# A change to a kernel

A Trainium2 kernel in raw Bass. Each change is traced through the code before it is run; then its result is given, and at the end why.

## The inputs

From the reference program:

~~~python
D_MODEL = 1024
BATCH = 1
SEQ = 256
DEPTH = 2
HEAD_DIM = 64
N_HEADS = D_MODEL // HEAD_DIM
SB_HEADS = N_HEADS // 4
DIL_HEADS = N_HEADS - SB_HEADS
DIL_PATTERNS = ((128, 1), (512, 4), (2048, 16))
DIL_GROUP_HEADS = DIL_HEADS // len(DIL_PATTERNS)
OUT_WIDTH = (SB_HEADS + DIL_GROUP_HEADS) * HEAD_DIM
BLOCK = 128
N_BUCKETS = 32
MAX_DISTANCE = 2048
D_FF = 2816
RWKV_HEAD = 64
RWKV_HEADS = D_MODEL // RWKV_HEAD
D_DECAY_LORA = 64
D_AAA_LORA = 64
D_GATE_LORA = 160
NORM_EPS = 1e-6
GN_EPS = 64e-5
NEG_INF = -1e30
N_EVEN = (DEPTH + 1) // 2
N_ODD = DEPTH // 2
D_PLE = 256
D_POOL = 512
D_CONV = D_MODEL - D_POOL
POOL_WINDOWS = (2, 4, 8, 16)
N_POOL_GROUPS = len(POOL_WINDOWS)
POOL_GROUP_DIM = D_POOL // N_POOL_GROUPS
CONV_WIDTH = 31
D_IN_PROJ = D_POOL + 2 * D_CONV
D_FF_DENSE = 2816
N_EXPERTS = 8
TOP_K = 2
D_FF_EXPERT = 3584
N_DENSE = (DEPTH + 1) // 2
N_MOE = DEPTH // 2
DEEPNORM_ALPHA = (2.0 * DEPTH) ** 0.25
DEEPNORM_BETA = (8.0 * DEPTH) ** -0.25
def setup_inputs(seed=0):
    out = dict(first_inputs(seed))
    for name, value in second_inputs(seed + 1).items():
        if name != "x":
            out[name + "_2"] = value
    return out
def setup_inputs(seed=0):
    import zlib
    import numpy as np
    out = dict(_drawn_inputs(seed))
    spreads = {}
    factors = {'attn_q_norm': 7.901,
     'attn_k_norm': 7.716,
     'rw_w1': 8.0,
     'rw_w2': 8.0,
     'rw_a2': 2.903,
     'rw_kk': 80.579,
     'rw_lnx_b': 8.0,
     'pool_scale_2': 23.347,
     'conv_b_2': 6.582,
     'conv_ln_g_2': 27.573,
     'conv_ln_b_2': 29.994}
    for name, (base, spread) in spreads.items():
        noise = np.random.default_rng([zlib.crc32(name.encode()), seed]).standard_normal(out[name].shape)
        drawn = base * np.exp(spread * noise) if base else spread * noise
        out[name] = __import__('jax').numpy.asarray(drawn.astype(out[name].dtype))
    for name, factor in factors.items():
        out[name] = (out[name] * factor).astype(out[name].dtype)
    return out
~~~

## The kernel

This version passes the check below. Parts that the changes do not touch are left out, as marked.

~~~python
from contextlib import ExitStack
import numpy as np
import concourse.bass as bass
from concourse import mybir
F32 = mybir.dt.float32
F32R = mybir.dt.float32r
ALU = mybir.AluOpType
ACT = mybir.ActivationFunctionType
AX_X = mybir.AxisListType.X
P = 128
D = 1024
T = 256
KT = D // P
TT = T // P
# ... lines 15 to 67 left out
def constant_arrays():
# ... lines 69 to 71 left out
        at = CONST_AT[name]
# ... lines 73 to 84 left out
    before = (row < col).astype(np.float32)
    stick = np.concatenate([before, np.ones((P, P), np.float32), before], axis=1)
    dil = []
    for tile in range(TT):
# ... lines 89 to 133 left out
    for layer in range(2):
# ... lines 135 to 154 left out
    def step(self, name):
        self.count += 1
        if self.counted:
            assert self.value[name] == self.count, (name, self.value[name], self.count)
        else:
            assert name not in self.value, name
            self.value[name] = self.count
        return self.semaphore, 1
    def at(self, name):
        return self.semaphore, self.value[name] if self.counted else 1
    def recount(self):
        self.count, self.counted = 0, True
class Uncounted:
    def silent(self, *args, **kwargs):
        return self
    matmul = transpose = activation = copy = mul = tensor_tensor = tensor_scalar = tensor_tensor_scan = silent
# ... lines 171 to 178 left out
class Kernel:
    def __init__(self, nc, ctx, dram, out):
# ... lines 181 to 206 left out
        self.bank = [ctx.enter_context(nc.psum_tensor(f"bank{i}", [P, 512], F32)) for i in range(8)]
# ... lines 208 to 215 left out
        self.moe_landed, self.out_written = sem("moe_tables_landed"), sem("out_written")
        self.src_hi, self.src = track("source_hi_ready"), track("source_ready")
        self.all_src_hi, self.all_src = track("all_source_hi_ready"), track("all_source_ready")
        self.x_added, self.x_normed = track("x_added"), track("x_normed")
# ... lines 220 to 233 left out
        self.ple_act, self.ple_dve = track("gate_scalar_done"), track("gate_vector_done")
# ... lines 235 to 239 left out
        self.store_mm, self.store_act = track("turned_out"), track("copied_out")
# ... lines 241 to 244 left out
        self.half = {(*stream[n][:2], s): j for j, (n, s) in enumerate(self.halves)}
# ... lines 246 to 252 left out
        self.slot, self.landing, self.before = [], [], []
# ... lines 254 to 272 left out
        at = CONST_AT[name]
# ... lines 274 to 279 left out
        at = slice((j % HALVES) * HALF, (j % HALVES + 1) * HALF)
# ... lines 281 to 283 left out
def blk(tile, k, w=T):
    return tile[:, k * w:(k + 1) * w]
# ... lines 286 to 291 left out
        before = [j for j, (m, _) in enumerate(k.halves) if m < n]
# ... lines 293 to 298 left out
def split_hi(k, name, i, part=None):
    for j in ahead(k, name, i, part, k.hi_done):
# ... lines 301 to 304 left out
        k.act.copy(k.weights(j)[0], raw_half(k, j)).then_inc(k.w_hi_ready, 1)
# ... lines 306 to 317 left out
def mm3(k, dst, w, at, src, src_at, start, stop, shared, moving_weights=False):
    for i, (a, b) in enumerate(((0, 0), (0, 1), (1, 0))):
        lhsT, rhs = (src[b][:, src_at], w[a][:, at]) if moving_weights else (w[a][:, at], src[b][:, src_at])
        ins = mm(k, dst, lhsT, rhs, start and i == 0, stop and i == 2, shared)
    return ins
def source_hi(k, fill, i, piece, width=T, src_hi=None):
    src_hi = src_hi or k.src_hi
    k.act.copy(blk(k.source[0], i, width), piece).then_inc(*src_hi.step((fill, i)))
# ... lines 326 to 339 left out
        ins = mm(k, k.bank[bank][:, 0:T], k.con("ones"), blk(k.sq, i), i == 0, i == n_k - 1)
# ... lines 341 to 357 left out
        ins = mm(k, k.bank[bank][:, 0:T], k.con("ones"), blk(z, i), i == 0, i == n_k - 1)
# ... lines 359 to 376 left out
def norm_to_x_scalar(k, f, z, gain, bias, layer):
    layer_norm_scalar(k, f, z, 4, KT)
    for i in range(KT):
        k.act.wait_ge(*k.normed.at((f, "scaled", i)))
        k.act.activation(blk(k.x, i), blk(z, i), ACT.Identity, bias=k.col(bias, layer * KT + i),
                         scale=1.0).then_inc(*k.x_normed.step((f, i)))
# ... lines 383 to 387 left out
def source_from_norm_scalar(k, fill, f, z, bias, layer, high):
    for i in range(KT):
        k.act.wait_ge(*k.normed.at((f, "scaled", i)))
        k.act.activation(high(i), blk(z, i), ACT.Identity, bias=k.col(bias, layer * KT + i),
                         scale=1.0).then_inc(*k.src_hi.step((fill, i)))
    for i in range(KT):
        k.act.activation(blk(k.x, i), blk(z, i), ACT.Identity, bias=k.col(bias, layer * KT + i),
                         scale=1.0).then_inc(*k.x_normed.step((f, i)))
def source_from_norm_vector(k, fill, z, bias, layer, high, low):
    for i in range(KT):
        k.dve.wait_ge(*k.src_hi.at((fill, i)))
        k.dve.scalar_tensor_tensor(low(i), blk(z, i), k.col(bias, layer * KT + i), high(i).bitcast(F32), ALU.add,
# ... lines 400 to 403 left out
        source_hi(k, fill, i, blk(k.x, i), src_hi=src_hi)
def split_x_vector(k, fill, src_hi=None, src=None):
    for i in range(KT):
        source_lo(k, fill, i, blk(k.x, i), src_hi=src_hi, src=src)
# ... lines 408 to 450 left out
def ffn_scalar(k, f, tr, names, first, n, late=False, scaled=False):
    product = "product" if late or scaled else "bank"
    gate_name, up_name, down_name = names
    for i in range(n):
# ... lines 455 to 458 left out
        for b in range(2):
# ... lines 460 to 472 left out
            k.act.copy(blk(k.hidden[0], j), piece).then_inc(*tr.gates.step((f, i, b, "hi")))
# ... lines 474 to 512 left out
def residual_vector(k, f, tr, names, first, n, scale):
    for c in range(KT):
        if c % 2 == 0:
            k.dve.wait_ge(*down_done(k, f, tr, names, first, n, c))
        k.dve.scalar_tensor_tensor(blk(k.x, c), k.bank[c // 2][:, (c % 2) * T:(c % 2 + 1) * T], scale, blk(k.x, c),
                                   ALU.mult, ALU.add).then_inc(*k.x_added.step((f, c)))
def deep_residual_vector(k, f, tr, names, first, n, z):
    for c in range(KT):
        if c % 2 == 0:
            k.dve.wait_ge(*down_done(k, f, tr, names, first, n, c))
        k.dve.scalar_tensor_tensor(blk(z, c), blk(k.x, c), ALPHA, k.bank[c // 2][:, (c % 2) * T:(c % 2 + 1) * T],
                                   ALU.mult, ALU.add).then_inc(*tr.hidden.step((f, "z", c)))
# ... lines 525 to 531 left out
def half_ffn_scalar(k, which, before):
    f = f"half{which}"
    for i in range(KT):
# ... lines 535 to 537 left out
        else:
            k.act.wait_ge(*k.x_added.at((before, i)))
# ... lines 540 to 554 left out
def project_tensor(k, name, i, bank, fill=None, tokens_first=False):
# ... lines 556 to 584 left out
        at = 3 * A
# ... lines 586 to 628 left out
        for slot, (j, tt) in enumerate(tasks):
            dilated_logits_tensor(k, a, j, tt, slot)
        for slot, (j, tt) in enumerate(tasks):
# ... lines 632 to 639 left out
        for slot, (j, tt) in enumerate(tasks):
# ... lines 641 to 654 left out
    rows, block, bank = slice(HEAD * (h % 2), HEAD * (h % 2) + HEAD), h // 2, k.bank[h]
# ... lines 656 to 660 left out
    bank, soft = k.bank[h], a.slot[h][:, N_LOGIT:2 * N_LOGIT]
# ... lines 662 to 667 left out
    rows, bank, wt = slice(HEAD * (h % 2), HEAD * (h % 2) + HEAD), k.bank[h], a.slot[h][:, 3 * N_LOGIT:4 * N_LOGIT]
# ... lines 669 to 685 left out
        ins = mm(k, k.bank[2 * slot + g // per_bank][:, a0:a0 + n_keys],
                 a.Q[rows, block * T + tt * P:block * T + (tt + 1) * P], a.K[rows, block * T:block * T + n_keys], True, True)
# ... lines 688 to 691 left out
def attention_scalar(k):
    a = AttentionTiles(k)
    squares_scalar(k, "attn", k.x, KT, lambda i: k.act.wait_ge(*k.x_added.at(("half0", i))))
# ... lines 695 to 698 left out
    for i in range(12):
        split_both(split_hi, k, "attn_w_in", i)
        k.act.wait_ge(*k.taken("attn_w_in", i))
        if i == 2 or i >= 9:
            block = 0 if i == 2 else i - 8
            for tt in range(TT):
                ins = k.act.copy(a.V[:, tt * D + block * T:tt * D + (block + 1) * T],
                                 k.bank[4 + i % 2][:, tt * T:(tt + 1) * T])
        else:
            ins = k.act.copy((a.Q, a.K)[i][:, 0:2 * T] if i < 2 else a.unit(i), k.bank[4 + i % 2][:, :])
# ... lines 709 to 726 left out
        if i == 4:
            for h in range(SB_HEADS):
                rows = slice(HEAD * (h % 2), HEAD * (h % 2) + HEAD)
                k.act.wait_ge(*k.at_mm.at(("stick_values", h)))
                k.act.copy(a.merged[rows, h // 2 * T:(h // 2 + 1) * T], k.bank[h][rows, 0:T])\
# ... lines 732 to 738 left out
    for j0 in (0, 2):
        tasks = [(j, tt) for j in (j0, j0 + 1) for tt in (1, 0)]
        for slot, (j, tt) in enumerate(tasks):
# ... lines 742 to 747 left out
        for slot, (j, tt) in enumerate(tasks):
            n = N_GROUPS * (tt + 1)
            pt = a.slot[slot][:, N_GROUPS * T:2 * N_GROUPS * T]
            for p0 in range(0, n, 4):
                m = min(4, n - p0)
                k.act.wait_ge(*k.at_mm.at(("turned", j, tt, p0 // 4)))
                k.act.copy(pt[:, p0 * P:(p0 + m) * P], k.bank[2 * slot + p0 // 4][:, 0:m * P])\
                    .then_inc(*k.at_act.step(("turned", j, tt, p0 // 4)))
        for slot, (j, tt) in enumerate(tasks):
# ... lines 757 to 759 left out
            k.act.copy(a.merged[rows, at:at + P], k.bank[2 * slot][rows, 0:P])\
# ... lines 761 to 766 left out
def attention_vector(k):
# ... lines 768 to 772 left out
    for i in range(12):
        split_both(split_lo, k, "attn_w_in", i)
        if i == 3:
            for h in range(SB_HEADS):
# ... lines 777 to 782 left out
                k.dve.tensor_tensor(soft, soft, absz, ALU.add).then_inc(*k.at_dve.step(("soft1", h)))
# ... lines 784 to 805 left out
    for j0 in (0, 2):
        tasks = [(j, tt) for j in (j0, j0 + 1) for tt in (1, 0)]
        for slot, (j, tt) in enumerate(tasks):
# ... lines 809 to 814 left out
            for i, a0 in enumerate(range(0, width, per_bank * n_keys)):
                n_c = min(per_bank * n_keys, width - a0)
                ins = k.dve.scalar_tensor_tensor(w4[:, a0:a0 + n_c], k.bank[2 * slot + i][:, 0:n_c], SCALE,
                                                 a.bias[:, off + a0:off + a0 + n_c], ALU.mult, ALU.add)
# ... lines 819 to 824 left out
        for slot, (j, tt) in enumerate(tasks):
# ... lines 826 to 837 left out
    for c in range(KT):
        if c == 0:
            k.dve.wait_ge(*k.taken("attn_w_out", 1))
        k.dve.scalar_tensor_tensor(blk(k.x, c), k.bank[c // 2][:, (c % 2) * T:(c % 2 + 1) * T], 1.0, blk(k.x, c),
                                   ALU.mult, ALU.add).then_inc(*k.x_added.step(("attn", c)))
def attention_gpsimd(k):
# ... lines 844 to 849 left out
    for j in range(GROUP_HEADS):
        ins = k.pool.tensor_tensor(a.bias[:, j * w3:(j + 1) * w3], a.bias[:, j * w3:(j + 1) * w3], a.dmask, ALU.add)
# ... lines 852 to 865 left out
        at = 9 * A + 4 * T
# ... lines 867 to 886 left out
    bank = k.bank[4 + q % 4]
    for j in range(2):
        for kt in range(KT):
# ... lines 890 to 897 left out
        ins = mm(k, k.bank[u][:, j * T:(j + 1) * T], k.con("head_ones"), blk(src, 2 * u + j), True, True)
# ... lines 899 to 903 left out
def turn_values_tensor(k, t, u, q):
    k.pe.wait_ge(*k.rw_act.at(q - 4))
    k.pe.wait_ge(*k.rw_act.at(values_at("project", u)))
    for j in range(2):
        for s in range(TT):
# ... lines 909 to 919 left out
        for kt in range(KT):
# ... lines 921 to 972 left out
    for kt in range(0, KT, PAIRS):
# ... lines 974 to 985 left out
        for kt in blocks:
# ... lines 987 to 991 left out
def rwkv_scalar(k):
    t = RwkvTiles(k)
    squares_scalar(k, "rwkv", k.x, KT, lambda i: k.act.wait_ge(*k.x_added.at(("half2", i))))
# ... lines 995 to 1011 left out
    for u in range(4):
        k.act.wait_ge(*k.raw_taken.at(("rw_wk", u)))
        k.act.copy(unit_of(t.kx, u), k.bank[4 + q % 4][:, :]).then_inc(*k.rw_act.step(q))
# ... lines 1015 to 1026 left out
    for u in range(4):
        k.act.wait_ge(*k.raw_taken.at(("rw_wr", u)))
        k.act.copy(unit_of(t.r, u), k.bank[4 + q % 4][:, :]).then_inc(*k.rw_act.step(q))
# ... lines 1030 to 1033 left out
    for c in range(0, KT, 2):
        k.act.wait_ge(*(k.raw_taken.at(("gate_out", 0)) if c == KT - 2 else k.rw_mm.at(("out", q))))
        k.act.copy(t.g[:, c * T:(c + 2) * T], k.bank[4 + q % 4][:, :]).then_inc(*k.rw_act.step(q))
        q += 1
    for what, u in VALUES:
        k.act.wait_ge(*(k.raw_taken.at(("rw_wv", u)) if what == "project" else k.rw_mm.at(("values", u))))
        k.act.copy(unit_of(t.v if what == "project" else t.VN, u), k.bank[4 + q % 4][:, :]).then_inc(*k.rw_act.step(q))
        q += 1
    k.act.wait_ge(*k.rw_act.at(q - 1))
    for kt in range(0, KT, PAIRS):
# ... lines 1044 to 1048 left out
def rwkv_vector(k):
# ... lines 1050 to 1058 left out
    def mixed(which, i):
        for kt in range(KT):
            dve.scalar_tensor_tensor(blk(t.xm[i], kt), blk(t.xx, kt), k.col("rw_mix", which * KT + kt),
                                     blk(k.xn, kt), ALU.mult, ALU.add).then_inc(*k.rw_dve.step((which, kt)))
# ... lines 1063 to 1068 left out
    for u in range(4):
        dve.wait_ge(*k.rw_act.at(2 + u))
        for c in (2 * u, 2 * u + 1):
            ins = dve.tensor_tensor_scan(blk(t.cum, c), k.con("restart"), blk(t.ld, c), 0.0, ALU.mult, ALU.add)
# ... lines 1073 to 1077 left out
    for u in range(4):
# ... lines 1079 to 1082 left out
        for c in (2 * u, 2 * u + 1):
            ins = dve.tensor_scalar(blk(t.tmp, c), blk(t.a, c), -1.0, k.col("rw_ka", c), ALU.add, ALU.mult)
        ins.then_inc(*ve.step(("ka", u)))
        dve.wait_ge(*ve.at(("ka", u)))
        dve.scalar_tensor_tensor(unit_of(t.kx, u), unit_of(t.tmp, u), 1.0, unit_of(t.kx, u), ALU.add, ALU.mult)\
# ... lines 1088 to 1122 left out
    for kt in range(0, KT, PAIRS):
        together(*(pair_vector(k, t, kt + i, i) for i in range(PAIRS)))
    for u in range(4):
        split_lo(k, "rw_wo", u)
        k.dve.wait_ge(*k.raw_taken.at(("rw_wo", u)))
        for j in range(2):
            c = 2 * u + j
            k.dve.tensor_tensor(blk(k.x, c), blk(k.x, c), wo_bank(k, u)[:, j * T:(j + 1) * T], ALU.add)\
                .then_inc(*k.x_added.step(("rwkv", c)))
# ... lines 1132 to 1140 left out
    for kt in range(0, KT, PAIRS):
# ... lines 1142 to 1146 left out
N_MAT = 2 * TT
# ... lines 1148 to 1162 left out
        at = 4 * N_MAT * C
# ... lines 1164 to 1170 left out
        self.S = [t.states[:, (slot * 4 + i) * HEAD:(slot * 4 + i + 1) * HEAD] for i in range(4)]
# ... lines 1172 to 1175 left out
        self.masks, self.kt = t.masks, kt
# ... lines 1177 to 1184 left out
def pair_tensor(k, t, kt, slot):
# ... lines 1186 to 1191 left out
    for s in range(TT):
# ... lines 1193 to 1199 left out
    for s in range(TT):
# ... lines 1201 to 1205 left out
    for s in range(TT):
# ... lines 1207 to 1211 left out
    for li, size in enumerate(LEVELS):
# ... lines 1213 to 1226 left out
        elif 1 < li < 4:
            dst, src = (("BH", z.bt), ("KH", z.kt_))[li - 2]
            pe.wait_ge(*g.at((kt, dst)))
            for s in range(TT):
# ... lines 1231 to 1280 left out
    for s in range(TT):
# ... lines 1282 to 1293 left out
def pair_scalar(k, t, kt, slot):
# ... lines 1295 to 1301 left out
    for li, size in enumerate(LEVELS):
        act.wait_ge(*p.at((kt, "x", li)))
        act.copy(half_columns(z.X[li], size, 0), dense(b0[:, 0:N_MAT * C // 2], size)).then_inc(*a.step((kt, "X", li)))
        if 0 < li < 4:
            name, dst = (("Xs", z.Xs), ("BH", z.BH), ("KH", z.KH))[li - 1]
            act.wait_ge(*p.at((kt, name)))
            act.copy(dst, b1[:, 0:T]).then_inc(*a.step((kt, name)))
        yield
        yield
    for n in range(4):
# ... lines 1312 to 1315 left out
        act.copy(z.U[part(c), s * P:(s + 1) * P], b1[part(c), 0:P]).then_inc(*a.step((kt, "U", n)))
        yield
        if n == 0:
            act.wait_ge(*p.at((kt, "S", 1)))
            act.copy(z.S[1], b0[:, 0:HEAD]).then_inc(*a.step((kt, "S", 1)))
        if n == 3:
            act.wait_ge(*p.at((kt, "y_states")))
            act.copy(z.y, b0[:, 0:T]).then_inc(*a.step((kt, "y")))
# ... lines 1324 to 1331 left out
def pair_vector(k, t, kt, slot):
# ... lines 1333 to 1339 left out
        half = 2 * N_MAT * C
# ... lines 1341 to 1347 left out
        for to, at, mask in ((z.Ti, 0, 8), (z.TiT, P, 2)):
# ... lines 1349 to 1351 left out
    dve.tensor_tensor(mats(z.Ti), mats(z.Ti), z.mask(9), ALU.add).then_inc(*d.step((kt, "t", -1)))
    dve.tensor_tensor(mats(z.TiT), mats(z.TiT), z.mask(9), ALU.add).then_inc(*d.step((kt, "TiT")))
    yield
    earlier = finish_vector(k, t, kt - PAIRS, slot) if kt >= PAIRS else None
    for li, size in enumerate(LEVELS):
# ... lines 1357 to 1365 left out
        dve.tensor_tensor(piece, piece, dense(b1[:, 0:N_MAT * C // 2], size), ALU.add).then_inc(*d.step((kt, "tt", li)))
        if not last:
            piece = half_columns(z.Ti, size, 0)
            dve.tensor_tensor(piece, piece, dense(b0[:, 0:N_MAT * C // 2], size), ALU.add)\
                .then_inc(*d.step((kt, "t", li)))
        yield
    for n in range(4):
        s, c = divmod(n, 2)
        if n > 0:
# ... lines 1375 to 1377 left out
            for h in range(2):
                piece = mat(z.Xs, 1 - c, 2 * s + h)
                ins = dve.tensor_tensor(piece, z.b[h][part(1 - c), P:P + HEAD], piece, ALU.add)
# ... lines 1381 to 1383 left out
        if n in (1, 2):
            dve.wait_ge(*p.at((kt, "S", n + 1)))
            dve.wait_ge(*(a.at((kt, "S", 1)) if n == 1 else d.at((kt, "S", n))))
            dve.scalar_tensor_tensor(z.S[n + 1], z.S[n], z.WC[:, n:n + 1], b0[:, 0:HEAD], ALU.mult, ALU.add)\
# ... lines 1388 to 1391 left out
    for c in range(2):
        piece = z.y.rearrange("p (s c t) -> p s c t", s=TT, c=2)[:, :, c, :]
        ins = dve.tensor_tensor(piece, z.b[c][:, 0:P].rearrange("p (s t) -> p s t", s=TT), piece, ALU.add)
# ... lines 1395 to 1397 left out
    chained(dve.scalar_tensor_tensor(z.y, b0[:, 0:T], -1.0 / HEAD, z.y, ALU.mult, ALU.add), "centred")
# ... lines 1399 to 1402 left out
def finish_vector(k, t, kt, slot):
# ... lines 1404 to 1412 left out
    dve.scalar_tensor_tensor(z.y, z.y, k.col("rw_lnx_b", kt), blk(t.bonus, kt), ALU.add, ALU.add)\
# ... lines 1414 to 1441 left out
    at = ARENA - 4 * TE_TAPS * P
# ... lines 1443 to 1446 left out
        ins = k.pool.tensor_scalar(tap_matrix(k, i), k.con("ident"), k.col("conv_w_2", (layer * CONV_WIDTH + j) * 4 + g),
                                   None, ALU.mult)
# ... lines 1449 to 1451 left out
        at = 0
# ... lines 1453 to 1492 left out
        ins = mm(k, k.bank[g][:, 0:T], w[:, g * P:(g + 1) * P], t.dd[:, g, :], True, True)
# ... lines 1494 to 1508 left out
    for half in range(2):
# ... lines 1510 to 1524 left out
    j, kt = k.half["w_out_2", 4 * layer + v, s], 2 * v + s
# ... lines 1526 to 1528 left out
        ins = mm3(k, k.bank[c // 2][:, (c % 2) * T:(c % 2 + 1) * T], k.weights(j), slice(c * P, (c + 1) * P),
                  k.source, slice(kt * T, (kt + 1) * T), kt == 0 and c % 2 == 0, kt == KT - 1, True)
# ... lines 1531 to 1533 left out
def mixer_scalar(k, layer):
    t = MixerTiles(k)
    if layer == 1:
        k.act.wait_ge(*k.x_added.at((("ple", 0), KT - 1)))
    k.act.dma_start(t.inv.rearrange("p g t -> p (g t)"), k.dram["inverse_count"]).then_inc(k.inverse_landed, 16)
    split_x_scalar(k, ("mix", layer), k.x_added, "half3" if layer == 0 else ("ple", 0))
    for q, u in enumerate(IN_ORDER):
        split_both(split_hi, k, "w_in_2", 6 * layer + u)
        bank, two = k.bank[4 + q % 4], slice(2 * (u % 2) * T, 2 * (u % 2) * T + 2 * T)
        k.act.wait_ge(*k.taken("w_in_2", 6 * layer + u))
        if u < 2:
            k.act.wait_ge(*k.mix_pool.at((layer, "zeroed")))
            ins = k.act.copy(t.up[:, 2 * u:2 * u + 2, PAD_POOL:UP], bank[:, :].rearrange("p (g t) -> p g t", g=2))
        elif u < 4:
            ins = k.act.copy(t.val[:, two], bank[:, :])
# ... lines 1549 to 1563 left out
    for g in range(4):
        k.act.wait_ge(*k.mix_dve.at((layer, "scaled", g)))
        k.act.activation(blk(t.y, g), blk(t.y, g), ACT.Silu, bias=k.col("conv_ln_b_2", layer * 4 + g), scale=1.0)\
            .then_inc(*k.mix_act.step((layer, "silu", g)))
        k.act.wait_ge(*k.mix_act.at((layer, "silu", g)))
        k.act.copy(blk(k.source[0], 4 + g), blk(t.y, g)).then_inc(*k.src_hi.step((f, g)))
# ... lines 1570 to 1572 left out
    for u in range(2):
        k.act.copy(blk(k.source[0], 2 + u, 2 * T), k.bank[6 + u][:, :]).then_inc(*k.src_hi.step((("point", layer), u)))
# ... lines 1575 to 1581 left out
def taps_vector(k, t, layer):
    for pair in ((0, 1), (2, 3)):
        for j in range(TE_TAPS, CONV_WIDTH):
            for g in pair:
                y, tap = blk(t.y, g), t.vp[:, g, j:j + T]
                w = k.col("conv_w_2", (layer * CONV_WIDTH + j) * 4 + g)
                if j == TE_TAPS:
                    k.dve.wait_ge(*k.mix_dve.at((layer, "v", g)))
                    ins = k.dve.tensor_scalar(y, tap, w, k.col("conv_b_2", layer * 4 + g), ALU.mult, ALU.add)
                else:
                    k.dve.wait_ge(*k.mix_dve.at((layer, "tap", g, j - 1)))
                    ins = k.dve.scalar_tensor_tensor(y, tap, w, y, ALU.mult, ALU.add)
# ... lines 1594 to 1598 left out
def mixer_vector(k, layer):
# ... lines 1600 to 1622 left out
    for g in range(4):
        k.dve.wait_ge(*k.mix_mm.at((layer, "taps", g // 2 * 2 + 1)))
        k.dve.wait_ge(*k.mix_dve.at((layer, "tap", g, CONV_WIDTH - 1)))
        k.dve.tensor_tensor(blk(t.y, g), blk(t.y, g), k.bank[6 + g // 2][:, (g % 2) * T:(g % 2 + 1) * T], ALU.add)\
# ... lines 1627 to 1646 left out
    for c in range(KT):
        if c % 2 == 0:
            k.dve.wait_ge(*(k.mix_mm.at((layer, "out", c // 2)) if c < KT - 2 else k.taken("w_out_2", 4 * layer + 3)))
        k.dve.scalar_tensor_tensor(blk(t.z, c), blk(k.x, c), ALPHA, k.bank[c // 2][:, (c % 2) * T:(c % 2 + 1) * T],
                                   ALU.mult, ALU.add).then_inc(*k.mix_dve.step((layer, "z", c)))
    norm_to_x_vector(k, ("ln1", layer), t.z, "ln1_g_2", layer)
    if layer == 0:
        source_from_norm_vector(k, "dense", t.z, "ln1_b_2", 0, lambda i: dense_source(k, 0, i), lambda i: dense_source(k, 1, i))
def source_lo_wide(k, fill, i, at, piece):
    k.dve.wait_ge(*k.src_hi.at((fill, i)))
    k.dve.tensor_tensor(blk(k.source[1], at, 2 * T), piece, blk(k.source[0], at, 2 * T).bitcast(F32), ALU.subtract)\
        .then_inc(*k.src.step((fill, i)))
def mixer_gpsimd(k, layer):
    t = MixerTiles(k)
    if layer == 0:
        k.pool.wait_ge(*k.x_added.at(("rwkv", KT - 1)))
        taps_gpsimd(k, 0)
    else:
        k.pool.wait_ge(*k.x_added.at((("ple", 0), KT - 1)))
    for tile in (t.up, t.s_a, t.s_b):
        k.pool.memset(tile[:, :, 0:PAD_POOL], 0.0)
    k.pool.memset(t.vp[:, :, 0:PAD_CONV], 0.0).then_inc(*k.mix_pool.step((layer, "zeroed")))
    k.pool.wait_ge(*k.mix_pool.at((layer, "zeroed")))
    k.pool.wait_ge(*k.mix_act.at((layer, "in", 1)))
    cur = t.up
    for i, w in enumerate(POOL_WINDOWS):
        dst = t.sums[i]
        k.pool.tensor_tensor(dst[:, i:4, PAD_POOL:UP], cur[:, i:4, PAD_POOL:UP],
                             cur[:, i:4, PAD_POOL - w // 2:UP - w // 2], ALU.add)\
            .then_inc(*k.mix_pool.step((layer, "sum", i)))
        k.pool.wait_ge(*k.mix_pool.at((layer, "sum", i)))
        cur = dst
    k.pool.wait_ge(k.inverse_landed, 16 * (layer + 1))
    for i in range(4):
        ins = k.pool.tensor_tensor(t.dd[:, i, :], t.sums[i][:, i, PAD_POOL:UP], t.inv[:, i, :], ALU.mult)
    ins.then_inc(*k.mix_pool.step((layer, "means")))
    k.pool.wait_ge(*k.mix_pool.at((layer, "means")))
    k.pool.tensor_tensor(t.dd, t.dd, t.up[:, :, PAD_POOL:UP], ALU.subtract).then_inc(*k.mix_pool.step((layer, "dd")))
def ln_to_x_tensor(k, f, z, ready):
    layer_norm_tensor(k, f, z, 4, KT, ready)
def dense_z(k):
    return k.arena[:, 7 * KT * T:8 * KT * T]
def moe_z(k):
    return k.arena[:, 8 * KT * T:9 * KT * T]
def per_layer_tensor(k, layer):
    row_product_tensor(k, "ple_w_2", layer, k.hidden, 0, lambda s: k.pe.wait_ge(*k.src.at((("p", layer), s))), True, True)
    for u in range(4):
        project_tensor(k, "ple_gate_w_2", 4 * layer + u, 4 + u, ("ln2", layer) if u == 0 else None)
def per_layer_tiles(k):
    A = KT * T
    return k.arena[:, 0:2 * T], k.arena[:, A:2 * A], k.arena[:, 2 * A:3 * A]
def per_layer_load_scalar(k, layer):
    k.act.dma_start(per_layer_tiles(k)[0], k.dram["p_2"][layer]).then_inc(k.p_landed, 16)
def per_layer_scalar(k, layer, ready):
    pT, gate, _ = per_layer_tiles(k)
    f, z = ("ln2", layer), (dense_z, moe_z)[layer](k)
    ready()
    k.act.wait_ge(k.p_landed, 16 * (layer + 1))
    for i in range(2):
        k.act.copy(blk(k.hidden[0], i), blk(pT, i)).then_inc(*k.src_hi.step((("p", layer), i)))
    split_hi(k, "ple_w_2", layer, 0)
    layer_norm_scalar(k, f, z, 4, KT)
    source_from_norm_scalar(k, f, f, z, "ln2_b_2", layer, lambda i: blk(k.source[0], i))
    split_hi(k, "ple_w_2", layer, 1)
    for u in range(4):
        split_both(split_hi, k, "ple_gate_w_2", 4 * layer + u)
        k.act.wait_ge(*k.taken("ple_gate_w_2", 4 * layer + u))
        k.act.activation(gate[:, 2 * u * T:(2 * u + 2) * T], k.bank[4 + u][:, :], ACT.Sigmoid)\
            .then_inc(*k.ple_act.step((layer, u)))
def per_layer_vector(k, layer):
    pT, gate, prod = per_layer_tiles(k)
    f, z = ("ln2", layer), (dense_z, moe_z)[layer](k)
    for i in range(2):
        k.dve.wait_ge(*k.src_hi.at((("p", layer), i)))
        k.dve.tensor_tensor(blk(k.hidden[1], i), blk(pT, i), blk(k.hidden[0], i).bitcast(F32), ALU.subtract)\
            .then_inc(*k.src.step((("p", layer), i)))
    split_lo(k, "ple_w_2", layer, 0)
    norm_to_x_vector(k, f, z, "ln2_g_2", layer)
    source_from_norm_vector(k, f, z, "ln2_b_2", layer, lambda i: blk(k.source[0], i), lambda i: blk(k.source[1], i))
    split_lo(k, "ple_w_2", layer, 1)
    for u in range(4):
        split_both(split_lo, k, "ple_gate_w_2", 4 * layer + u)
# ... lines 1729 to 1739 stand in the diff
        A = KT * T
        self.small = k.arena[:, 4096:4096 + 2 * 64]
        table = k.arena[:, 4224:4224 + 8 * 16]
        self.chosen, self.gates, self.place = (table[:, i * 16:(i + 1) * 16] for i in range(3))
        self.most = table[:, 48:49]
        self.earlier, self.ramp = k.arena[:, 6 * A:6 * A + P], k.arena[:, 6 * A + P:6 * A + 2 * P]
        self.rows = k.arena[0:E, 0:E * P]
        self.gT, self.wide = k.arena[0:E, 1024:1024 + T], k.arena[:, 1280:1280 + E * T]
        self.x_nat = k.arena[:, 3 * A:4 * A]
        self.pick = [k.arena[:, 4 * A + i * T:4 * A + (i + 1) * T] for i in range(2)]
        self.pick_g = [k.arena[:, 4 * A + (2 + i) * T:4 * A + (3 + i) * T] for i in range(2)]
        self.back = [k.arena[:, 4 * A + (4 + i) * T:4 * A + (5 + i) * T] for i in range(2)]
        self.y_own = [k.arena[:, 5 * A + i * D:5 * A + (i + 1) * D] for i in range(2)]
        self.z = moe_z(k)
def route_tensor(k):
    t = MoeTiles(k)
    at = PARAM_AT["router_w_2"]
    for tt in range(TT):
        for kt in range(KT):
            if tt == 0:
                k.pe.wait_ge(*k.x_normed.at((("ln1", 1), kt)))
            ins = mm(k, k.bank[6][:, tt * E:(tt + 1) * E], k.x[:, kt * T + tt * P:kt * T + (tt + 1) * P],
                     k.param[:, at + kt * E:at + (kt + 1) * E], kt == 0, kt == KT - 1)
    ins.then_inc(*k.route_mm.step("logits"))
    first, second = t.chosen[:, 0:E], t.chosen[:, E:2 * E]
    ones, bank = k.con("ones"), k.bank[7]
    k.pe.wait_ge(k.moe_landed, 32)
    k.pe.wait_ge(*k.route_dve.at(("gates", 1)))
    mm(k, bank[:, 0:E], t.earlier, first, True, True)
    mm(k, bank[:, E:2 * E], ones, first, True, False)
    mm(k, bank[:, E:2 * E], t.earlier, second, False, True)
    mm(k, bank[:, 2 * E:3 * E], ones, first, True, False)
    mm(k, bank[:, 2 * E:3 * E], ones, second, False, True).then_inc(*k.route_mm.step("places"))
    k.pe.wait_ge(*k.route_dve.at("crowded"))
def route_scalar(k):
    t = MoeTiles(k)
    A = KT * T
    k.act.wait_ge(*k.x_normed.at((("ln1", 1), KT - 1)))
    k.act.dma_start(k.arena[:, 6 * A:6 * A + 2 * P], k.dram["moe_tables"]).then_inc(k.moe_landed, 16)
    k.act.dma_start(t.rows, k.dram["expert_rows"]).then_inc(k.moe_landed, 16)
    for tt in range(TT):
        dif, w2 = t.small[:, tt * 64 + 35:tt * 64 + 36], t.small[:, tt * 64 + 37:tt * 64 + 38]
        k.act.wait_ge(*k.route_dve.at(("difference", tt)))
        k.act.activation(w2, dif, ACT.Exp).then_inc(*k.route_act.step(tt))
    k.act.wait_ge(k.moe_landed, 32)
    k.act.wait_ge(*k.route_dve.at("crowded"))
def route_vector(k, tile_limit):
    t = MoeTiles(k)
    iota = k.con("iota")
    k.dve.wait_ge(*k.route_mm.at("logits"))
    for tt in range(TT):
        s = t.small[:, tt * 64:(tt + 1) * 64]
        lg, eq, o1, o2 = (s[:, i * 8:(i + 1) * 8] for i in range(4))
        m1, m2, i1, dif, w1, w2 = (s[:, 32 + i:33 + i] for i in range(6))
        here = slice(tt * E, (tt + 1) * E)
        def chained(ins, name):
            ins.then_inc(*k.route_dve.step((name, tt)))
            k.dve.wait_ge(*k.route_dve.at((name, tt)))
        chained(k.dve.tensor_copy(lg, k.bank[6][:, here]), "logits")
        for n, m, hot in ((1, m1, o1), (2, m2, o2)):
            chained(k.dve.tensor_reduce(m, lg, AX_X, ALU.max), ("max", n))
            chained(k.dve.tensor_scalar(eq, lg, m, 1e9, ALU.is_lt, ALU.mult), ("below", n))
            chained(k.dve.tensor_tensor(eq, eq, iota, ALU.add), ("order", n))
            chained(k.dve.tensor_reduce(i1, eq, AX_X, ALU.min), ("first", n))
            chained(k.dve.tensor_scalar(hot, iota, i1, None, ALU.is_equal), ("hot", n))
            chained(k.dve.scalar_tensor_tensor(lg, hot, -3e38, lg, ALU.mult, ALU.add), ("rest", n))
        k.dve.tensor_tensor(dif, m2, m1, ALU.subtract).then_inc(*k.route_dve.step(("difference", tt)))
        k.dve.wait_ge(*k.route_act.at(tt))
        chained(k.dve.tensor_scalar(w1, w2, 1.0, None, ALU.add), "w1")
        chained(k.dve.reciprocal(w1, w1), "inverse")
        chained(k.dve.tensor_tensor(w2, w2, w1, ALU.mult), "w2")
        chained(k.dve.tensor_tensor(t.chosen[:, here], o1, o2, ALU.add), "chosen")
        chained(k.dve.tensor_scalar(o1, o1, w1, None, ALU.mult), "o1")
        chained(k.dve.scalar_tensor_tensor(t.gates[:, here], o2, w2, o1, ALU.mult, ALU.add), "gates")
    k.dve.wait_ge(*k.route_mm.at("places"))
    k.dve.tensor_copy(t.place, k.bank[7][:, 0:2 * E])
    k.dve.tensor_reduce(t.most, k.bank[7][:, 2 * E:3 * E], AX_X, ALU.max).then_inc(*k.route_dve.step("most"))
    k.dve.wait_ge(*k.route_dve.at("most"))
    k.dve.tensor_scalar(k.crowded[:, :], t.most, float(tile_limit), None, ALU.is_gt).then_inc(*k.route_dve.step("crowded"))
    k.dve.wait_ge(*k.route_dve.at("crowded"))
# ... lines 1820 to 1832 left out
    before = k.hi_done, k.lo_done
# ... lines 1834 to 1841 left out
    after = k.hi_done, k.lo_done
# ... lines 1843 to 1866 left out
def all_tensor(k):
    t = MoeTiles(k)
    for tt in range(TT):
        ins = k.pe.transpose(k.bank[6][0:E, tt * P:(tt + 1) * P], t.gates[:, tt * E:(tt + 1) * E], k.con("ident"))
# ... lines 1871 to 1885 left out
def all_scalar(k):
    t = MoeTiles(k)
    k.act.wait_ge(*k.spread_mm.at("turned"))
    k.act.copy(t.gT, k.bank[6][0:E, 0:T]).then_inc(*k.spread_act.step("turned"))
    for e in range(0, E, 2):
        k.act.wait_ge(*k.spread_mm.at(e))
        k.act.copy(t.wide[:, e * T:(e + 2) * T], k.bank[4 + e // 2 % 2][:, :]).then_inc(*k.spread_act.step(e))
    split_x_scalar(k, "all", k.x_normed, ("ln1", 1), k.all_src_hi)
    n = E * EXPERT_UNITS
    tr = k.all
    for i in range(n):
        for u in (2 * i, 2 * i + 1):
            split_both(split_hi, k, EXPERT_IN, u)
        for b in range(2):
# ... lines 1900 to 1908 left out
            k.act.copy(blk(k.hidden[0], j), piece).then_inc(*tr.gates.step(("all", i, b, "hi")))
# ... lines 1910 to 1939 left out
def own_tensor(k):
# ... lines 1941 to 1950 left out
    def gather(e):
# ... lines 1952 to 1955 left out
        for half in range(2):
            bank = spare_bank(ve.at(("gathered", e, half)))
            for k4 in range(4):
                for tt in range(TT):
# ... lines 1960 to 1963 left out
        bank = spare_bank(sc.at(("back", e)))
        for tt in range(TT):
# ... lines 1966 to 1969 left out
        bank = k.bank[4 + n % 2]
# ... lines 1971 to 1983 left out
        bank = spare_bank(ve.at(("hidden", n)))
# ... lines 1985 to 2011 left out
    for tt in range(TT):
        for half in range(2):
# ... lines 2014 to 2037 left out
def own_scalar(k):
# ... lines 2039 to 2041 left out
    def gather(e, spare):
        q = e % 2
        for half in range(2):
# ... lines 2045 to 2048 left out
            k.act.copy(blk(k.source[0], 2 * q + half, 2 * T), k.bank[6 + spare % 2][:, :])\
# ... lines 2050 to 2052 left out
        k.act.copy(t.back[q], k.bank[6 + spare % 2][:, 0:T]).then_inc(*sc.step(("back", e)))
        return spare
    def turn(n, spare):
# ... lines 2056 to 2059 left out
        k.act.copy(blk(k.hidden[0], n % 2), k.bank[6 + spare % 2][:, 0:T]).then_inc(*sc.step(("hidden", n)))
        return spare
    def down(n):
        e, i = divmod(n, EXPERT_UNITS)
        split_both(split_hi, k, EXPERT_DOWN, n)
        if i == EXPERT_UNITS - 1:
# ... lines 2066 to 2068 left out
            for c in range(2):
                ins = k.act.copy(t.y_own[e % 2][:, c * 512:(c + 1) * 512], k.bank[2 * (e % 2) + c][:, :])
            ins.then_inc(*sc.step(("y", e)))
    for tt in range(TT):
        for half in range(2):
            spare += 1
            k.act.wait_ge(*mt.at(("x", tt, half)))
            k.act.copy(t.x_nat[:, tt * D + half * 512:tt * D + (half + 1) * 512], k.bank[6 + spare % 2][:, :])\
# ... lines 2077 to 2093 left out
        if i == GATHER_AT and e < E - 1:
            spare = gather(e + 1, spare)
    turn(last, spare)
    down(last)
def own_vector(k):
    t = MoeTiles(k)
    mt, sc, ve = k.own_mm, k.own_act, k.own_dve
    spare = 4
    def gather(e, spare):
        q = e % 2
        if e >= 2:
            k.dve.wait_ge(*k.taken(EXPERT_IN, 2 * (e - 1) * EXPERT_UNITS - 1))
            k.dve.wait_ge(*mt.at(("z", e - 2, 3)))
        for tt in range(TT):
            at, c = slice(tt * P, (tt + 1) * P), slice(tt * E + e, tt * E + e + 1)
            k.dve.tensor_scalar(t.pick[q][:, at], t.ramp, t.place[:, c], t.chosen[:, c], ALU.is_equal, ALU.mult)
            ins = k.dve.tensor_scalar(t.pick_g[q][:, at], t.ramp, t.place[:, c], t.gates[:, c], ALU.is_equal, ALU.mult)
        ins.then_inc(*ve.step(("pick", e)))
        for half in range(2):
            spare += 1
            at = 2 * q + half
            k.dve.wait_ge(*sc.at(("gathered", e, half)))
            k.dve.tensor_tensor(blk(k.source[1], at, 2 * T), k.bank[6 + spare % 2][:, :],
                                blk(k.source[0], at, 2 * T).bitcast(F32), ALU.subtract)\
                .then_inc(*ve.step(("gathered", e, half)))
        return spare + 1
    def turn(n, spare):
        spare += 1
        k.dve.wait_ge(*sc.at(("hidden", n)))
        k.dve.tensor_tensor(blk(k.hidden[1], n % 2), k.bank[6 + spare % 2][:, 0:T],
                            blk(k.hidden[0], n % 2).bitcast(F32), ALU.subtract).then_inc(*ve.step(("hidden", n)))
        return spare
    def scatter(e, spare):
        for u in range(4):
            spare += 1
            piece = t.z[:, 2 * u * T:(2 * u + 2) * T]
            k.dve.wait_ge(*mt.at(("z", e, u)))
            k.dve.wait_ge(*(ve.at("z") if e == 0 else ve.at(("z", e - 1, u))))
            k.dve.tensor_tensor(piece, piece, k.bank[6 + spare % 2][:, :], ALU.add).then_inc(*ve.step(("z", e, u)))
        return spare
    k.dve.wait_ge(*k.x_normed.at((("ln1", 1), KT - 1)))
    k.dve.tensor_scalar(t.z, k.x[:, :], ALPHA, None, ALU.mult).then_inc(*ve.step("z"))
    k.dve.wait_ge(k.moe_landed, 32)
    spare = gather(0, spare)
    last = E * EXPERT_UNITS - 1
    for n in range(last + 1):
        e, i = divmod(n, EXPERT_UNITS)
        split_both(split_lo, k, EXPERT_IN, 2 * n)
        if n > 0:
            spare = turn(n - 1, spare)
        split_both(split_lo, k, EXPERT_IN, 2 * n + 1)
        piece = blk(k.act_buf, n % 2)
        k.dve.wait_ge(*sc.at(("silu", n)))
        k.dve.tensor_tensor(piece, piece, k.bank[4 + n % 2][:, T:2 * T], ALU.mult).then_inc(*ve.step(("product", n)))
        if n > 0:
            split_both(split_lo, k, EXPERT_DOWN, n - 1)
        if i == 2 and e > 0:
            spare = scatter(e - 1, spare)
        if i == GATHER_AT and e < E - 1:
            spare = gather(e + 1, spare)
    spare = turn(last, spare)
    split_both(split_lo, k, EXPERT_DOWN, last)
    scatter(E - 1, spare)
    k.dve.wait_ge(*ve.at(("z", E - 1, 3)))
    k.dve.memset(t.most, 0.0).then_inc(k.moe_done, 1)
def tensor_program(k):
    half_ffn_tensor(k, 0)
    attention_tensor(k)
    half_ffn_tensor(k, 1)
    half_ffn_tensor(k, 2)
    rwkv_tensor(k)
    half_ffn_tensor(k, 3)
    mixer_tensor(k, 0)
    z = MixerTiles(k).z
    ln_to_x_tensor(k, ("ln1", 0), z, lambda c: k.pe.wait_ge(*k.mix_dve.at((0, "z", c))))
    ffn_tensor(k, "dense", k.ffn, DENSE_NAMES, 0, FFN_UNITS)
    ln_to_x_tensor(k, ("ln2", 0), dense_z(k), lambda c: k.pe.wait_ge(*k.ffn.hidden.at(("dense", "z", c))))
    per_layer_tensor(k, 0)
    mixer_tensor(k, 1)
    ln_to_x_tensor(k, ("ln1", 1), z, lambda c: k.pe.wait_ge(*k.mix_dve.at((1, "z", c))))
# ... lines 2174 to 2187 stand in the diff
    k.act.dma_start(k.param[:, :], k.dram["params"]).then_inc(k.x_landed, 16)
    k.act.dma_start(k.x[:, :], k.dram["x"]).then_inc(k.x_landed, 16)
    k.act.wait_ge(k.x_landed, 32)
    k.act.dma_start(k.const[:, :], k.dram["consts"]).then_inc(k.consts_landed, 16)
    half_ffn_scalar(k, 0, None)
    attention_scalar(k)
    half_ffn_scalar(k, 1, "attn")
    half_ffn_scalar(k, 2, "half1")
    rwkv_scalar(k)
    half_ffn_scalar(k, 3, "rwkv")
    mixer_scalar(k, 0)
    per_layer_load_scalar(k, 0)
    ffn_scalar(k, "dense", k.ffn, DENSE_NAMES, 0, FFN_UNITS)
    per_layer_scalar(k, 0, lambda: k.act.wait_ge(*k.taken(DENSE_NAMES[2], FFN_UNITS - 1)))
    mixer_scalar(k, 1)
    moe_scalar(k)
# ... lines 2204 to 2216 stand in the diff
    attention_vector(k)
    half_ffn_vector(k, 1)
    half_ffn_vector(k, 2)
    rwkv_vector(k)
    half_ffn_vector(k, 3)
    mixer_vector(k, 0)
    ffn_vector(k, "dense", k.ffn, DENSE_NAMES, 0, FFN_UNITS)
    deep_residual_vector(k, "dense", k.ffn, DENSE_NAMES, 0, FFN_UNITS, dense_z(k))
    per_layer_vector(k, 0)
    mixer_vector(k, 1)
    moe_vector(k, tile_limit)
    per_layer_vector(k, 1)
def gpsimd_program(k):
    k.pool.wait_ge(k.x_landed, 32)
    attention_gpsimd(k)
    rwkv_gpsimd(k)
    mixer_gpsimd(k, 0)
    k.pool.wait_ge(*k.x_normed.at((("ln1", 0), KT - 1)))
    taps_gpsimd(k, 1)
    mixer_gpsimd(k, 1)
    k.pool.wait_ge(k.moe_done, 1)
def sync_program(k):
    for n, (name, i, _) in enumerate(k.stream):
        if k.before[n] is not None:
            before_name, before_i, split = k.stream[k.before[n]]
            if split:
                k.sp.wait_ge(k.w_ready, k.half[before_name, before_i, 1] + 1)
            else:
                k.sp.wait_ge(*k.raw_taken.at((before_name, before_i)))
        elif n == 1:
            k.sp.wait_ge(k.x_landed, 32)
        elif n == k.first_wide:
            k.sp.wait_ge(*k.mix_mm.at((1, "taps", 3)))
        src = k.dram[name][i]
        rows, cols = src.shape
        k.sp.dma_start(k.raw_slots[k.slot[n]][0:rows, 0:cols], src).then_inc(k.slot_landed[k.slot[n]], 16)
def kernel_body(nc, dram, out, tile_limit=P):
    with ExitStack() as ctx:
        k = Kernel(nc, ctx, dram, out)
        for real in (False, True):
            k.begin(real)
            tensor_program(k)
            scalar_program(k)
            vector_program(k, tile_limit)
            gpsimd_program(k)
            sync_program(k)
def column_units(w):
    w = np.asarray(w)
    w = w.reshape(-1, KT, P, w.shape[-1] // CHUNK, CHUNK)
    return np.ascontiguousarray(w.transpose(0, 3, 2, 1, 4)).reshape(-1, P, UNIT)
def side_by_side(a, b):
    w = np.stack([column_units(a), column_units(b)], axis=1).reshape(-1, 2, P, KT, CHUNK)
    return np.ascontiguousarray(w.reshape(-1, 2, P, 2, KT // 2, CHUNK).transpose(0, 3, 2, 4, 1, 5)).reshape(-1, P, UNIT)
def row_units(w):
    w = np.asarray(w).reshape(-1, 2, P, D)
    return np.ascontiguousarray(w.transpose(0, 2, 1, 3)).reshape(-1, P, UNIT)
def token_T(a):
    f = a.shape[-1]
    return np.ascontiguousarray(a.reshape(T, f // P, P).transpose(2, 1, 0)).reshape(P, f // P * T)
def lay_out(inp):
    d = dict(constant_arrays())
    d["x"] = token_T(inp["x"].reshape(T, D))
    d["p_2"] = np.stack([token_T(inp["p_2"][i].reshape(T, -1)) for i in range(2)])
    cols = []
    for name, n in PARAMS:
        a = np.asarray(inp[name])
        if name in ("attn_q_norm", "attn_k_norm"):
            c = np.concatenate([a.reshape(HEAD, 1)] * 2, axis=0)
        elif name == "router_w_2":
            c = a.reshape(KT, P, N_EXPERTS).transpose(1, 0, 2).reshape(P, -1)
        else:
            c = a.reshape(n, P).T
        cols.append(c)
    d["params"] = np.ascontiguousarray(np.concatenate(cols, axis=1))
    for name in ("ffn_w_gate", "ffn_w_up", "attn_w_in", "rw_wr", "rw_wk", "rw_wv", "rw_wo", "w_in_2",
                 "dense_w1_2", "dense_w3_2", "ple_gate_w_2"):
        d[name] = column_units(inp[name])
    d["exp_in_2"] = side_by_side(inp["exp_w1_2"], inp["exp_w3_2"])
    for name in ("ffn_w_down", "attn_w_out", "dense_w2_2", "exp_w2_2", "ple_w_2", "w_out_2"):
        d[name] = row_units(inp[name])
# ... lines 2297 to 2309 left out
    for j in range(GROUP_HEADS):
        for tile in range(TT):
# ... lines 2312 to 2328 left out
~~~

## The check

Each version is built for the chip and then run in the instruction-level simulator with its race detector on. The run must end, and the outputs must be finite and agree with the reference within bounds. A version can fail by a data race, a semaphore race, a deadlock, NaN or inf, wrong values, a read of memory that it has not written, or a refusal by the build. The simulator fills memory that was never written with NaN and refuses most reads of bytes that still belong to an earlier tile.

## Change 1, to the kernel above

~~~diff
--- before.py
+++ after.py
@@ -1729,11 +1729,11 @@
         k.dve.wait_ge(*k.ple_act.at((layer, u)))
         k.dve.tensor_tensor(prod[:, 2 * u * T:(2 * u + 2) * T], gate[:, 2 * u * T:(2 * u + 2) * T], k.bank[u][:, :],
                             ALU.mult).then_inc(*k.ple_dve.step((layer, u)))
-    k.dve.wait_ge(*k.ple_dve.at((layer, 3)))
-    k.dve.wait_ge(*k.x_normed.at((f, KT - 1)))
-    for c in range(KT):
-        k.dve.tensor_tensor(blk(k.x, c), blk(k.x, c), blk(prod, c), ALU.add)\
-            .then_inc(*k.x_added.step((("ple", layer), c)))
+        k.dve.wait_ge(*k.ple_dve.at((layer, u)))
+        for c in (2 * u, 2 * u + 1):
+            k.dve.wait_ge(*k.x_normed.at((f, c)))
+            k.dve.tensor_tensor(blk(k.x, c), blk(k.x, c), blk(prod, c), ALU.add)\
+                .then_inc(*k.x_added.step((("ple", layer), c)))
 E = N_EXPERTS
 class MoeTiles:
     def __init__(self, k):
@@ -2174,14 +2174,13 @@
     moe_tensor(k)
     ln_to_x_tensor(k, ("ln2", 1), moe_z(k), lambda c: None)
     per_layer_tensor(k, 1)
-    for tt in range(TT):
-        for half in range(2):
+    for half in range(2):
+        for tt in range(TT):
             q = 2 * tt + half
-            if q == 0:
-                k.pe.wait_ge(*k.x_added.at((("ple", 1), KT - 1)))
+            k.pe.wait_ge(*k.x_added.at((("ple", 1), 4 * half + 3)))
             for i in range(4):
                 kt = 4 * half + i
-                ins = k.pe.transpose(k.bank[4 + q][:, i * P:(i + 1) * P], k.x[:, kt * T + tt * P:kt * T + (tt + 1) * P],
+                ins = k.pe.transpose(k.bank[4 + 2 * half + tt][:, i * P:(i + 1) * P], k.x[:, kt * T + tt * P:kt * T + (tt + 1) * P],
                                      k.con("ident"))
             ins.then_inc(*k.store_mm.step(q))
 def scalar_program(k):
@@ -2204,13 +2203,15 @@
     per_layer_load_scalar(k, 1)
     per_layer_scalar(k, 1, lambda: None)
     nat = k.arena[:, 0:TT * D]
-    for q in range(2 * TT):
-        k.act.wait_ge(*k.store_mm.at(q))
-        k.act.copy(nat[:, q * 512:(q + 1) * 512], k.bank[4 + q][:, :]).then_inc(*k.store_act.step(q))
-    k.act.wait_ge(*k.store_act.at(2 * TT - 1))
-    k.act.dma_start(k.out.rearrange("(s p) d -> p s d", p=P), nat.rearrange("p (s d) -> p s d", s=TT))\
-        .then_inc(k.out_written, 16)
-    k.act.wait_ge(k.out_written, 16)
+    for half in range(2):
+        for tt in range(TT):
+            q = 2 * tt + half
+            k.act.wait_ge(*k.store_mm.at(q))
+            k.act.copy(nat[:, q * 512:(q + 1) * 512], k.bank[4 + 2 * half + tt][:, :]).then_inc(*k.store_act.step(q))
+            k.act.wait_ge(*k.store_act.at(q))
+            k.act.dma_start(k.out[tt * P:(tt + 1) * P, half * 512:(half + 1) * 512], nat[:, q * 512:(q + 1) * 512])\
+                .then_inc(k.out_written, 16)
+    k.act.wait_ge(k.out_written, 16 * 2 * TT)
 def vector_program(k, tile_limit):
     k.dve.wait_ge(k.x_landed, 32)
     half_ffn_vector(k, 0)
~~~

### Trace

1. The diff by hunk.
 - Hunk 1, `per_layer_vector`: the adds into `k.x` move inside the `u` loop. The single waits on `ple_dve (layer, 3)` and `x_normed (f, KT-1)` become waits on `(layer, u)` and `(f, c)`. Touched: `k.x`, `prod`, `ple_dve`, `x_normed`, `x_added`.
 - Hunk 2, tail of `tensor_program`: `half` becomes the outer loop. Each pass waits for `x_added (("ple", 1), 4 * half + 3)`. The bank goes from `4 + q` to `4 + 2 * half + tt`. Touched: banks 4-7, `k.x`, `store_mm`.
 - Hunk 3, tail of the scalar program: same loop order and banks, a `store_act` wait per piece, four output DMAs in place of one, final wait 64. Touched: `nat`, `k.out`, `store_act`, `out_written`.

2. Vector loop, RAW on `prod` and `k.x`. At u=0 the DVE waits `ple_act (layer, 0)`, writes `prod[:, 0:512]` with `.then_inc(*k.ple_dve.step((layer, u)))`, waits for that count, and adds `blk(prod, 0)` and `blk(prod, 1)`, columns 0:256 and 256:512. At u=2 the product covers 1024:1536 and blocks 4 and 5 are the same columns. At u=3 it covers 1536:2048, blocks 6 and 7. The Trainium skill warns that a same-engine read after write on VectorE needs a semaphore; `k.dve.wait_ge(*k.ple_dve.at((layer, u)))` supplies it. `k.x` block c is written by ACT in `source_from_norm_scalar` with `x_normed.step((f, i))`, and f is `("ln2", layer)` on both sides, so each add waits for its own block.

3. Counting. `step` gives each track its next number in program order, and the second pass asserts that the numbers agree. `x_added` still steps c = 0..7 in rising order, so `(("ple", 0), KT - 1)` remains the last of its group. Every printed `x_added.step` is on the DVE, so no other engine's increment could meet these waits early. `ple_dve` steps stay u = 0..3. Closed.

4. Could the earlier adds wait in a cycle? At u=0 the DVE needs `x_normed (f, 0)` and `(f, 1)`. ACT issues all eight `x_normed` activations before its `ple_gate_w_2` loop, hence before sigmoid 0, which the DVE has already waited for. The DVE then goes on to `split_both(split_lo, ...)` for u=1. ACT's sigmoid 1 needs PE project 1; neither of them needs the adds. No cycle arises.

5. Does layer 0's next consumer lose an order when the two block waits go? `mixer_scalar(k, 1)` opens with a wait on `(("ple", 0), KT - 1)`, before the `t.inv` DMA and before `split_x_scalar` rewrites `source[0]`. That count comes after `ple_act (0, 3)`, after ACT's `taken` wait for gate unit 3, after PE's last read of the source. `mixer_gpsimd(k, 1)` also waits for block 7. The orders hold.

6. PE tail, bank reuse. Before, one wait on block 7 covered all four sigmoids. Now half 0 waits only for block 3. Is a bank still being read by `k.act.activation(gate..., k.bank[4 + u][:, :], ACT.Sigmoid)`? Block 3 is added in trip u=1, after `ple_act (1, 0)` and `(1, 1)`, so sigmoids on banks 4 and 5 have finished. Half 0 uses `4 + 0 + tt`, banks 4 and 5. Sigmoids 2 and 3 may still read banks 6 and 7, which are other banks. With the old `4 + q`, half 0 tt=1 would have gone to bank 6; the new index avoids exactly that. Half 1 waits for block 7, after sigmoids 2 and 3, and uses banks 6 and 7.

 DVE products 2 and 3 read banks 2 and 3 meanwhile, disjoint from 4 and 5. The Trainium skill says a collision is by bank and quadrant, so these pairs are clean.

7. PE tail, data. Half 0 reads kt 0..3 of `k.x`, all added by block 3; the DVE may then be writing blocks 4..7, other columns. Half 1 reads kt 4..7 after block 7. PE has issued all four `project_tensor` calls before the first transpose, so waiting for block 3 cannot hold back work that the DVE needs. Each bank takes four transposes of 128 columns, 512 fp32, exactly one bank.

8. Scalar tail. ACT follows q = 0, 2, 1, 3, the order of PE's `store_mm.step(q)`, so the counts are 1, 2, 3, 4 in both places. The copy of q reads bank `4 + 2 * half + tt`: banks 4, 5, 6, 7, each after its own count. ACT copying bank 4 while PE writes bank 5 is a different bank. `store_act` also steps 0, 2, 1, 3, and the DMA follows the wait for its own copy.

9. Does `nat` now overlap live arena data? `nat` is columns 0:2048. `gate` is 2048:4096 and `prod` 4096:6144, both still live for u=2 and 3, and neither overlaps. `pT` at 0:512 was read by ACT and by the DVE's `hidden[1]` subtraction; the DVE's read precedes its `x_added` increment for block 3, which PE and then ACT wait for. MoE's `z` at `8 * KT * T` is far away. A DMA reading piece q sees no later write, since the four pieces are disjoint.

10. Output DMA. Piece q = 2*tt + half holds `nat` columns tt*1024 + half*512, and the target is rows tt*128 onward, columns half*512 onward. For q=2 that is rows 128:256, columns 0:512, source 1024:1536, matching [128, 512] shapes. Previously `rearrange("(s p) d -> p s d")` put row s*128+p at the same place, so values agree. The targets are disjoint and together cover 256 by 1024.

11. Semaphore `out_written`. Four DMAs share it, and the Trainium skill warns that intermediate counts with several DMAs in flight say nothing certain. The only wait is `16 * 2 * TT` = 64, the sum of all four, so no partial count is ever used and the end waits for every byte. The DMAs are issued from ACT, a legal queue, with SBUF source and DRAM target.

12. Weighing. No fault was met on any printed line. The riskiest new access is PE's half 0 transposes into banks 4 and 5 while sigmoids 2 and 3 may be running; `k.pe.wait_ge(*k.x_added.at((("ple", 1), 4 * half + 3)))` together with the index `4 + 2 * half + tt` closes it. The forecast is that the kernel builds, ends and gives the same values.

Verdict before the run: it passes the check (chance of passing: 94 in 100).

### Result

The version passed the check. It also gave the right result on a Trainium2 chip.

## Why change 1 passed

A near version failed with a data race:

~~~text
PsumBankConflict: PSUM bank conflict (core 0): PE WRITE(bank6) and the earlier Activation READ(bank6) both use PSUM bank 6, partitions 0-31, and nothing orders them: the earlier instruction is Activation instruction #2124 and engine PE is only synchronized with Activation instructions through #2123.
Prior Instruction I-45247 : ACT Activation wait:S[weights_taken]>=1092 out=[dt.float32@arena_set+3072:[[23296, 128], [1, 512]]] in=[dt.float32@bank6_set:[[512, 128], [1, 512]], 0, 1, 0] func=ActivationFunctionType.Sigmoid  update:S[gate_scalar_done]++1
[cut]
~~~

From that version to this one:

~~~diff
--- before.py
+++ after.py
@@ -2181,5 +2181,5 @@
             for i in range(4):
                 kt = 4 * half + i
-                ins = k.pe.transpose(k.bank[4 + q][:, i * P:(i + 1) * P], k.x[:, kt * T + tt * P:kt * T + (tt + 1) * P],
+                ins = k.pe.transpose(k.bank[4 + 2 * half + tt][:, i * P:(i + 1) * P], k.x[:, kt * T + tt * P:kt * T + (tt + 1) * P],
                                      k.con("ident"))
             ins.then_inc(*k.store_mm.step(q))
@@ -2208,5 +2208,5 @@
             q = 2 * tt + half
             k.act.wait_ge(*k.store_mm.at(q))
-            k.act.copy(nat[:, q * 512:(q + 1) * 512], k.bank[4 + q][:, :]).then_inc(*k.store_act.step(q))
+            k.act.copy(nat[:, q * 512:(q + 1) * 512], k.bank[4 + 2 * half + tt][:, :]).then_inc(*k.store_act.step(q))
             k.act.wait_ge(*k.store_act.at(q))
             k.act.dma_start(k.out[tt * P:(tt + 1) * P, half * 512:(half + 1) * 512], nat[:, q * 512:(q + 1) * 512])\
~~~

The easiest place to break is the tail's half 0. It now starts after `x_added (("ple", 1), 3)`, while gate sigmoids 2 and 3 may still be reading banks 6 and 7.

Block 3 is added in trip u=1 of `per_layer_vector`, after `k.dve.wait_ge(*k.ple_act.at((layer, u)))` for u=0 and u=1. PE's wait therefore proves only that sigmoids 0 and 1, on banks 4 and 5, are done. The index `4 + 2 * half + tt` puts half 0 in exactly those banks. Half 1 waits for block 7, which follows sigmoids 2 and 3, and takes banks 6 and 7.

The near version had the same waits but `k.bank[4 + q]`. With `q = 2 * tt + half`, half 0, tt=1 gives q=2, bank 6. The message names a PE write to bank 6 against ACT's Sigmoid read of it, whose output at `arena_set+3072` is `gate[:, 2 * u * T:...]` for u=2 (2048 + 1024). PE was synchronized through ACT #2123, one short of that #2124.

In the kernel before the change `4 + q` also stood, but there PE first waited for `KT - 1`, after all four sigmoids.

The rule that nothing may leave a bank's two engines unordered comes from the message; the skill's PSUM page agrees, by bank and quadrant.

The trace in hindsight. The forecast was right. Step 6 decided it: it tied block 3 to sigmoids 0 and 1, and stated that the old index would have sent half 0, tt=1 to bank 6, which is the pair in the near version's message. Steps 4 and 5 lean on left-out bodies: `project_tensor`, `split_both` and what `taken` waits for. The pass settles those doubts for the simulator: no cycle and no lost order. The separate chip run gave the right result. Step 11's sum of 64 and step 10's address match also stand.

To carry over. When a single late wait is split into earlier per-half waits, list which bank readers each new wait proves finished, and check that each half writes only those banks.
